# A change to a kernel

A Trainium2 kernel in raw Bass. Each change is traced through the code before it is run; then its result is given, and at the end why.

## The inputs

From the reference program:

~~~python
D_MODEL = 1024
BATCH = 1
SEQ = 512
DEPTH = 2
DEC_BATCH = 8
DEC_SEQ = 4
PAST_LEN = 1024
PAGE_SIZE = 128
N_AB_LAYERS = (DEPTH + 1) // 2
N_C_LAYERS = DEPTH // 2
N_HEADS_A = 8
HEAD_DIM_A = 64
ATTN_W = N_HEADS_A * HEAD_DIM_A
MOBA_BLOCK = 256
MOBA_TOPK = 3
Q_CHUNK = 32
CONV_CH = D_MODEL // 2
CONV_W = 3
IN_AB = 3 * ATTN_W + 3 * CONV_CH
CHUNK_C = 128
N_GROUPS_C = 8
C_WIDTH = D_MODEL
C_GROUP = C_WIDTH // N_GROUPS_C
D_FF = 4 * D_MODEL
EPS = 1e-6
kernel_name = "moba_shortconv_gmlp_hybrid_step"
_drawn_inputs = setup_inputs
def setup_inputs(seed: int = 0) -> dict:
    key = jax.random.key(seed)
    ks = jax.random.split(key, 24)
    n_pages = PAST_LEN // PAGE_SIZE
    n_used = DEC_BATCH * n_pages
    n_pool = n_used + n_used // 4
    page_table = jax.random.permutation(ks[0], n_pool)[:n_used].reshape(DEC_BATCH, n_pages).astype(jnp.int32)
    def nrm(k, shape, scale=1.0):
        return jax.random.normal(k, shape, jnp.float32) * scale
    return {
        "x_prompt": nrm(ks[1], (BATCH, SEQ, D_MODEL)),
        "x_sample": nrm(ks[2], (DEC_BATCH, DEC_SEQ, D_MODEL)),
        "cache_k": nrm(ks[3], (N_AB_LAYERS, n_pool, PAGE_SIZE, N_HEADS_A, HEAD_DIM_A)),
        "cache_v": nrm(ks[4], (N_AB_LAYERS, n_pool, PAGE_SIZE, N_HEADS_A, HEAD_DIM_A)),
        "state_conv": nrm(ks[5], (N_AB_LAYERS, DEC_BATCH, CONV_W - 1, CONV_CH)),
        "page_table": page_table,
        "c_prompt": nrm(ks[6], (BATCH, D_MODEL)),
        "c_sample": nrm(ks[7], (DEC_BATCH, D_MODEL)),
        "norm_g": 1.0 + nrm(ks[8], (DEPTH, 2, D_MODEL), 0.02),
        "w_ada": nrm(ks[9], (DEPTH, D_MODEL, 6 * D_MODEL), D_MODEL ** -0.5),
        "b_ada": nrm(ks[10], (DEPTH, 6 * D_MODEL), 0.02),
        "w_in_ab": nrm(ks[11], (N_AB_LAYERS, D_MODEL, IN_AB), D_MODEL ** -0.5),
        "conv_w": nrm(ks[12], (N_AB_LAYERS, CONV_W, CONV_CH), CONV_W ** -0.5),
        "w_out_ab": nrm(ks[13], (N_AB_LAYERS, ATTN_W + CONV_CH, D_MODEL), (ATTN_W + CONV_CH) ** -0.5),
        "w_in_c": nrm(ks[14], (N_C_LAYERS, D_MODEL, 2 * C_WIDTH), D_MODEL ** -0.5),
        "g_v": 1.0 + nrm(ks[15], (N_C_LAYERS, C_WIDTH), 0.02),
        "w_s": nrm(ks[16], (N_C_LAYERS, N_GROUPS_C, CHUNK_C, CHUNK_C), CHUNK_C ** -0.5),
        "b_s": 1.0 + nrm(ks[17], (N_C_LAYERS, N_GROUPS_C, CHUNK_C), 0.02),
        "w_out_c": nrm(ks[18], (N_C_LAYERS, C_WIDTH, D_MODEL), C_WIDTH ** -0.5),
        "w_ff1": nrm(ks[19], (DEPTH, D_MODEL, D_FF), D_MODEL ** -0.5),
        "w_ff2": nrm(ks[20], (DEPTH, D_FF, D_MODEL), D_FF ** -0.5),
        "g_final": 1.0 + nrm(ks[21], (D_MODEL,), 0.02),
    }
def setup_inputs(seed=0):
    import zlib
    import numpy as np
    out = dict(_drawn_inputs(seed))
    spreads = {}
    factors = {'g_v': 2.883, 'b_s': 7.503, 'g_final': 2.733}
    for name, (base, spread) in spreads.items():
        noise = np.random.default_rng([zlib.crc32(name.encode()), seed]).standard_normal(out[name].shape)
        drawn = base * np.exp(spread * noise) if base else spread * noise
        out[name] = __import__('jax').numpy.asarray(drawn.astype(out[name].dtype))
    for name, factor in factors.items():
        out[name] = (out[name] * factor).astype(out[name].dtype)
    return out
~~~

## The kernel

This version passes the check below. Parts that the changes do not touch are left out, as marked.

~~~python
import concourse.bass as bass
from concourse import mybir
from contextlib import ExitStack
import numpy as np
D = 1024
KC = D // 128
NH, HD = 8, 64
SEQ = 512
NB, NT = 8, 4
PAGE, NPAGES = 128, 8
PAST = PAGE * NPAGES
POOL_PAGES = 80
HALF = 256 + 16
LA = 3
WSLOTS = 4
EPS = 1e-6
SCALE = HD ** -0.5
NEG = -1e30
T_AB, T_OUT, T_FF0, T_C, T_OUTC, T_FF1, T_END = 0, 24, 32, 96, 112, 120, 184
def trunk_kernel(nc, a, out):
    f32, f32r, i32 = mybir.dt.float32, mybir.dt.float32r, mybir.dt.int32
    ALU = mybir.AluOpType
    ACT = mybir.ActivationFunctionType
    AX = mybir.AxisListType
    ds = bass.ds
    top = [16512]
    def place(name, shape, dt=f32, at=None):
        size = 4 * int(np.prod(shape[1:]))
        if at is None:
            at = top[0]
            top[0] += (size + 31) // 32 * 32
        return nc.alloc_sbuf_tensor_at(name, shape, dt, offset=at)
    raw = place("raw_panels", [128, 2, KC, 256])
    w_hi = place("w_hi", [128, WSLOTS, KC, 128], f32r)
    w_lo = place("w_lo", [128, WSLOTS, KC, 128], f32r)
    x = place("x_resid", [128, KC, 2, HALF])
# ... lines 37 to 119 left out
    P = place("P", [128, 2, 1280], at=S0 + 2048)
    PT = place("PT", [128, 1280], at=S0 + 12288)
# ... lines 122 to 131 left out
    with ctx:
        G = [ctx.enter_context(nc.psum_tensor(f"gemm{i}", [128, 2, 512], f32)) for i in range(2)]
        XA = ctx.enter_context(nc.psum_tensor("aux_ps", [128, 2, 512], f32))
        ST = ctx.enter_context(nc.psum_tensor("stat_ps", [128, 2, 512], f32))
        AP, TP = XA[:, 0, :], XA[:, 1, :]
        def sem(name):
            return ctx.enter_context(nc.semaphore(name))
        raw_in = [sem("raw_in0"), sem("raw_in1")]
        hi_done, lo_done = sem("hi_done"), sem("lo_done")
        unit_done = sem("unit_done")
        psum_free = sem("psum_free")
        res_tmp, relu_r, relu_hi, hid_rdy = sem("res_tmp"), sem("relu_r"), sem("relu_hi"), sem("hid_rdy")
        ada0_in = [sem(f"ada0_in{k}") for k in range(KC)]
# ... lines 145 to 175 left out
        BANKS = [G[0][:, 0, :], G[0][:, 1, :], G[1][:, 0, :], G[1][:, 1, :]]
        def bt(ap):
            return ap.rearrange("p h (b t) -> p h b t", t=NT)
        def per_row(rows):
            return rows.rearrange("p (h b) -> p h b", h=2).unsqueeze(3).broadcast_to([128, 2, 4, NT])
        def tok(buf, c, tt):
            return buf[:, c, tt // 2, 128 * (tt % 2):128 * (tt % 2) + 128]
        QOFF = [0, 128, 384, 768]
        VB = [XA[:, :, :], ST[:, :, :]]
        SCB = [BANKS[2][:, 0:128], BANKS[3][:, 0:256], BANKS[2][:, 128:512], AP]
        PTO = [0, 512, 896, 1152]
        PTB = [TP, ST[:, 0, 0:384], BANKS[3][:, 256:512], ST[:, 0, 384:512]]
        OUTB = ST[:, 1, :]
        KTB = [BANKS[2], BANKS[3], TP]
        PTT = [TP, BANKS[2], BANKS[3]]
        TMA = [AP, TP, ST[:, 0, :], ST[:, 1, :]]
        TMB = [BANKS[2], BANKS[3], ST[:, 0, :], ST[:, 1, :], TP, ST[:, 0, :], ST[:, 1, :], TP]
        TMB_USED = {5: 3, 6: 4, 7: 5}
        SD_EXP, SD_P, SD_O2, SD_STEPS = 17, 19, 22, 30
        SD0 = UD0 = HR0 = 1
        MAX_STEPS, NRM_STEPS = 6, 5
        HALF_AT = {0: 2, 1: 3, 2: 4, 3: 5, 5: 6, 6: 7}
        CV_STEPS = 14
        N_STORES = 2 + 2 + 4 + 4 + 2 + 1
        N_CONST = 12
        ADA0 = [ada_w[:, 0, :], ada_w[:, 1, :]] + [ada_h[:, i, :] for i in range(4)] + [ada_b[:, i, :] for i in range(2)]
        KV_OUT = 4
        MIX = [0, 1, 4, 2, 5, 6, 7, 3]
        def mix_src(c):
            return ab[:, c, :, :] if c < 4 else ab[:, 8 + c, :, :]
        block = ctx.enter_context(nc.Block())
        @block.sync
        def _(sp):
# ... lines 209 to 216 left out
            sp.dma_start(vec_rows2[:, :], a["conv_w"].rearrange("l w (c n) -> (l w c) n", n=128)).then_inc(vec_in, 16)
            def load_panel(p, slot, src, wait=True):
                if wait:
                    sp.wait_ge(lo_done, 2 * p - 2)
                sp.dma_start(raw[:, slot, :, :], src).then_inc(raw_in[slot], 16)
            def two_panels(p, view, col, rows=None):
                for s in range(2):
                    src = view[:, :, ds(col + 256 * s, 256)] if rows is None else view[:, ds(rows, KC), ds(col + 256 * s, 256)]
                    load_panel(p + s, s, src)
# ... lines 226 to 238 left out
            def load_pages(m0, cache):
                _, page = nc.values_load_multi_w_load_instructions(pages_ix[0:1, ds(m0, 8)], engines=(mybir.EngineType.SP,),
                                                                   min_val=0, max_val=POOL_PAGES - 1)
                for s in range(8):
                    sp.wait_ge(page_free, m0 + s + 1)
                    sp.dma_start(kv_ring[:, s, :],
                                 a[cache][0].rearrange("a p h d -> a p (h d)")[ds(page[s], 1), :, :]
                                 .rearrange("a p n -> (a p) n")).then_inc(pg_in[s], 16)
# ... lines 247 to 256 left out
            def load_ff(layer, p0):
                with sp.Fori(0, 4) as b:
                    with sp.Fori(0, 2) as i:
                        two_panels(p0 + 8 * b + 2 * i, ff1_v[layer], 1024 * b + 512 * i)
                    with sp.Fori(0, 2) as i:
                        two_panels(p0 + 8 * b + 4 + 2 * i, ff2_v[layer], 512 * i, rows=KC * b)
            load_ff(0, T_FF0 // 2)
            for part, col in ((0, D), (4, 0)):
                with sp.Fori(0, 2) as i:
                    two_panels(T_C // 2 + part + 2 * i, panel["in_c"], col + 512 * i)
            with sp.Fori(0, 2) as i:
                two_panels(T_OUTC // 2 + 2 * i, panel["out_c"], 512 * i)
            load_ff(1, T_FF1 // 2)
            for tt in range(4):
                sp.wait_ge(fin["y"], tt + 1)
# ... lines 272 to 277 left out
        def _(pool):
            def load_ada(c, slot, src):
                pool.wait_ge(ada_used, c - 1)
                pool.dma_start(ada_w[:, slot, :], src).then_inc(ada_in[slot], 16)
            ada_v = [a["w_ada"][l].rearrange("(k p) (g n) -> g p k n", p=128, n=2048) for l in range(2)]
            def add_squares(s, m):
                pool.wait_ge(s["sq"], m + 1)
                if m > 1:
                    pool.wait_ge(s["acc"], m - 1)
                nc.gpsimd.tensor_tensor(ssq[:, :, :], ssq[:, :, :], sq[:, m % 2, :, :], ALU.add).then_inc(s["acc"], 1)
# ... lines 288 to 328 left out
            def did(ins):
                n[0] += 1
                ins.then_inc(cv, 1)
            def after():
                pool.wait_ge(cv, n[0])
            def smp(ap):
                return ap.rearrange("p (h b) t -> p h b t", h=2)
# ... lines 336 to 363 left out
            for ch in range(4):
                pool.wait_ge(psum_free, 2 + 21 + ch)
                did(nc.gpsimd.tensor_tensor(ab[:, 12 + ch, :, :], ab[:, 16 + ch, :, :], ab[:, 12 + ch, :, :], ALU.mult))
            pool.wait_ge(cv_ev, 2)
# ... lines 368 to 399 left out
            for c in range(KC):
                pool.wait_ge(psum_free, 2 + T_END - KC + c + 1)
                if c >= 2:
                    pool.wait_ge(fin["tp"], c - 1)
                nc.gpsimd.tensor_copy(x_smp[:, c % 2, :].rearrange("p (h n) -> p h n", h=2), x[:, c, :, 256:272]).then_inc(fin["smp"], 1)
        @block.scalar
        def _(act):
            A = nc.scalar.activation
            def split_hi(u):
                q, s = u
                act.wait_ge(raw_in[(s // 2) % 2], 16 * q + 16)
                if not (isinstance(q, int) and 4 * q + s < 4):
                    act.wait_ge(unit_done, UD0 + 4 * q + s - 3)
                A(w_hi[:, s, :, :], raw[:, (s // 2) % 2, :, 128 * (s % 2):128 * (s % 2) + 128], ACT.Copy).then_inc(hi_done, 1)
            def ahead(q, s):
                return (q + (s + LA) // 4, (s + LA) % 4)
            def step_copy(q, s, idx, dst=None):
                t = 4 * q + s
                split_hi(ahead(q, s))
                copy_out(t, s % 2, ab if dst is None else dst, idx)
            def copy_out(t, slot, dst, idx):
                act.wait_ge(unit_done, UD0 + t + 1)
                A(dst[:, ds(idx, 1), :, :], G[slot][:, :, 0:HALF].unsqueeze(1), ACT.Copy).then_inc(psum_free, 1)
            def step_relu(q, s, j, m):
                t = 4 * q + s
                split_hi(ahead(q, s))
                act.wait_ge(unit_done, UD0 + t + 1)
                act.wait_ge(psum_free, t + 1)
                A(rel[:, s % 2, :, :], G[s % 2][:, :, 0:HALF], ACT.Relu).then_inc(relu_r, 1)
                act.wait_ge(relu_r, j + 1)
                A(hid_hi[:, ds(m, 1), :, :], rel[:, s % 2, :, :].unsqueeze(1), ACT.Square).then_inc(relu_hi, 1)
            def step_none(q, s):
                split_hi(ahead(q, s))
            def ada_copy(g):
                act.wait_ge(ada_used, 8 * g + 8)
                act.wait_ge(ada_tp, g)
                A(ada_sb[:, :], AP[:, :], ACT.Copy).then_inc(ada_copied, 1)
            def square(s, m):
                if m == 0:
                    A(ssq[:, :, :], x[:, m, :, :], ACT.Square).then_inc(s["sq"], 1)
                    return
                if m >= 3:
                    act.wait_ge(s["acc"], m - 2)
                A(sq[:, m % 2, :, :], x[:, m, :, :], ACT.Square).then_inc(s["sq"], 1)
            def norm_rstd(s):
                act.wait_ge(s["st"], 1)
                A(lnt[:, :, :], ST[:, :, 0:HALF], ACT.Ln, bias=eps_t[:, 0:1], scale=1.0 / D).then_inc(s["rs"], 1)
                act.wait_ge(s["rs"], 1)
                A(rstd[:, :, :], lnt[:, :, :], ACT.Exp, scale=-0.5).then_inc(s["rs"], 1)
            def resid_and_squares(T, s, at=None):
                for m in range(KC):
                    t = T + m
                    if at and m in at:
                        at[m]()
                    step_none(t // 4, t % 4)
                    if m >= 1:
                        act.wait_ge(psum_free, 2 + t)
                        square(s, m - 1)
                act.wait_ge(psum_free, 2 + T + KC)
                square(s, KC - 1)
            def norm_apply(nn, between=None):
# ... lines 461 to 527 left out
            def exps(h):
                act.wait_ge(a_max, MAX_STEPS * (h + 1))
                for i in range(4):
                    sl = P[:, h % 2, QOFF[i]:QOFF[i] + 128 * (i + 1)]
                    A(sl, sl, ACT.Exp, bias=pm[:, h % 2, 4 + i:5 + i], scale=SCALE,
                      accum_out=pm[:, h % 2, 8 + i:9 + i]).then_inc(a_exp, 1)
            def mix(n0, n1):
                for c in MIX[n0:n1]:
                    if c >= 4:
                        act.wait_ge(cv, 4 * CV_STEPS + c - 3)
                    else:
                        act.wait_ge(a_out, c + 1)
                    A(h_hi[:, c, :, :], mix_src(c), ACT.Copy).then_inc(mix_hi, 1)
# ... lines 541 to 566 left out
            def token_chunk(c):
                act.wait_ge(fin["tp"], c + 1)
                A(y_all[:, 0:4, 128 * c:128 * c + 128], VB[c % 2][:, 0, :].rearrange("p (t n) -> p t n", t=4), ACT.Copy)
                A(y_all[0:32, 4, 128 * c:128 * c + 128], VB[c % 2][0:32, 1, 0:128], ACT.Copy)
                if c:
                    act.wait_ge(fin["sq"], c)
                for tt in range(5):
                    m = 128 if tt < 4 else 32
                    src = VB[c % 2][:, 0, 128 * tt:128 * tt + 128] if tt < 4 else VB[c % 2][0:32, 1, 0:128]
                    ins = A(fin_junk[0:m, tt, :], src, ACT.Square, scale=D ** -0.5, accum_out=fin_ss[0:m, c, tt:tt + 1])
                ins.then_inc(fin["sq"], 1)
            def ff(layer, T0, s_next=None):
                J = 32 * layer
                q0 = T0 // 4
                def up(b, ada):
                    for s in range(8):
                        if s == 7 and ada:
                            ada_copy(3 + b)
                        step_relu(q0 + 4 * b + s // 4, s % 4, J + 8 * b + s, s)
                def up_short(b):
                    with act.Fori(0, 2) as i:
                        for s in range(4):
                            step_relu(q0 + 4 * b + i, s, J + 8 * b + 4 * i + s, 4 * i + s)
                def down(b):
                    with act.Fori(0, 2) as i:
                        for s in range(4):
                            step_none(q0 + 4 * b + 2 + i, s)
                ada = layer == 0
                up(0, ada)
                down(0)
                with act.Fori(1, 3) as b:
                    up(b, True) if ada else up_short(b)
                    down(b)
                up_short(3)
                if layer == 0:
                    resid_and_squares(T0 + 56, s_next)
                    return
                act.wait_ge(fin["zero"], 1)
                for m in range(KC):
                    t = T0 + 56 + m
                    if t + LA < T_END:
                        step_none(t // 4, t % 4)
                    if m >= 1:
                        token_chunk(m - 1)
                token_chunk(KC - 1)
            norm_rstd(norm[1])
            norm_apply(1)
            ff(0, T_FF0, norm[2])
            norm_rstd(norm[2])
            norm_apply(2)
            for t in range(T_C, T_C + 8):
                step_copy(t // 4, t % 4, t - T_C, dst=v_T)
            act.wait_ge(psum_free, 2 + T_C + 8)
            A(v_smp[:, :, :].rearrange("p c (h n) -> p c h n", h=2), v_T[:, :, :, 256:272], ACT.Copy).then_inc(v_rows, 1)
            def v_rms(tt):
                m = 128 if tt < 4 else 32
                act.wait_ge(v_pe, tt + 1)
                if tt:
                    act.wait_ge(v_act, 3 * tt)
                A(junk[0:m, :], VB[tt % 2][0:m, :, :].rearrange("p a n -> p (a n)"), ACT.Square,
                  accum_out=vst[0:m, 0, tt:tt + 1]).then_inc(v_act, 1)
                act.wait_ge(v_act, 3 * tt + 1)
                A(vst[0:m, 1, tt:tt + 1], vst[0:m, 0, tt:tt + 1], ACT.Ln, bias=eps_t[0:m, 0:1], scale=1.0 / D).then_inc(v_act, 1)
                act.wait_ge(v_act, 3 * tt + 2)
                A(vst[0:m, 2, tt:tt + 1], vst[0:m, 1, tt:tt + 1], ACT.Exp, scale=-0.5).then_inc(v_act, 1)
            for tt in (0, 1):
                v_rms(tt)
            step_none((T_C + 8) // 4, 0)
            for tt in (2, 3, 4):
                v_rms(tt)
            for m in range(8):
                if m:
                    step_none((T_C + 8 + m) // 4, m % 4)
                act.wait_ge(psum_free, 2 + T_C + 8 + m + 1)
                A(hid_hi[:, m, :, :], gated[:, :, :], ACT.Copy).then_inc(g_hi, 1)
            act.wait_ge(out_done, 16 * N_STORES)
            resid_and_squares(T_OUTC, norm[3])
            norm_rstd(norm[3])
            norm_apply(3)
            ff(1, T_FF1)
            act.wait_ge(fin["rs"], 1)
            A(fin_r[:, 1, :], fin_r[:, 0, :], ACT.Ln, bias=eps_t[:, 0:1]).then_inc(fin["rs"], 1)
# ... lines 649 to 651 left out
        def _(dve):
            V = nc.vector
            def split_lo(u):
                q, s = u
                dve.wait_ge(hi_done, 4 * q + s + 1)
                V.tensor_tensor(w_lo[:, s, :, :], raw[:, (s // 2) % 2, :, 128 * (s % 2):128 * (s % 2) + 128],
                                w_hi[:, s, :, :].bitcast(f32), ALU.subtract).then_inc(lo_done, 1)
            def ahead(q, s):
                return (q + (s + LA) // 4, (s + LA) % 4)
            def step_copy(q, s):
                split_lo(ahead(q, s))
            def step_relu(q, s, j, m):
                t = 4 * q + s
                split_lo(ahead(q, s))
                dve.wait_ge(relu_r, j + 1)
                dve.wait_ge(hid_rdy, HR0 + j)
                V.scalar_tensor_tensor(ffv[:, :, :], G[s % 2][:, :, 0:HALF], 0.0, rel[:, s % 2, :, :],
                                       ALU.max, ALU.mult).then_inc(psum_free, 1)
                dve.wait_ge(psum_free, t + 3)
                dve.wait_ge(relu_hi, j + 1)
                V.tensor_tensor(hid_lo[:, ds(m, 1), :, :], ffv[:, :, :].unsqueeze(1),
                                hid_hi[:, ds(m, 1), :, :].bitcast(f32), ALU.subtract).then_inc(hid_rdy, 1)
            def step_resid(q, s, r, m, gate, last=False):
# ... lines 675 to 677 left out
                dve.wait_ge(unit_done, UD0 + t + 1)
                dve.wait_ge(psum_free, t + 2)
                V.tensor_tensor(bt(rtmp[:, :, :]), bt(gs[s % 2]),
                                per_row(adaT[:, ds(gate + m, 1), 1:9].rearrange("p a r -> p (a r)")), ALU.mult).then_inc(res_tmp, 1)
# ... lines 682 to 685 left out
                xs = x[:, ds(m, 1), :, 256:272].rearrange("p a h n -> p (a h) n")
                V.tensor_tensor(xs, xs, rtmp[:, :, :], ALU.add).then_inc(psum_free, 1)
            def ada_turn(g):
                dve.wait_ge(ada_tp, g + 1)
                for m in range(4):
                    ins = V.tensor_tensor(
                        adaT[:, ds(16 * g, 16), :].rearrange("p (j m) r -> p j m r", m=4)[:, :, m, :],
                        TP[:, 128 * m:128 * m + 128].rearrange("p (j r) -> p j r", j=4)[:, :, 0:9],
                        vec[:, ds(16 * g, 16)].rearrange("p (j m) -> p j m", m=4)[:, :, m].unsqueeze(2).broadcast_to([128, 4, 9]),
                        ALU.add)
                ins.then_inc(ada_T, 1)
# ... lines 697 to 705 left out
                def front(c):
                    if c >= 2:
                        dve.wait_ge(s["hf"], c - 1)
                        dve.wait_ge(s["s1"], c - 1)
                    V.tensor_tensor(uu[:, c % 2, :, :], x[:, c, :, :], rstd[:, :, :], ALU.mult).then_inc(s["u"], 1)
# ... lines 711 to 739 left out
            for t in range(12):
                step_copy(t // 4, t % 4)
                if t == 9:
                    ada_turn(1)
            dve.wait_ge(psum_free, 2 + 12)
            V.memset(q_bd[:, :, :], 0.0).then_inc(qz, 1)
            dve.wait_ge(qz, 1)
            with dve.Fori(0, 2) as g:
                base = SD0 + SD_STEPS * g
                n = [0]
                def did(ins):
                    n[0] += 1
                    ins.then_inc(sd, 1)
                def after():
                    dve.wait_ge(sd, base + n[0])
# ... lines 755 to 763 left out
                def two_blocks(i):
                    did(V.tensor_reduce(sm[:, 2 * i:2 * i + 2], ST[:, i, :].rearrange("p (b n) -> p b n", b=2), AX.X, ALU.add))
                    did(V.scalar_tensor_tensor(s_sb[:, 512 * i:512 * i + 512].rearrange("p (b n) -> p b n", b=2),
                                               k_row[:, :].unsqueeze(1).broadcast_to([128, 2, 256]), slope_row[:, 0:1],
                                               ST[:, i, :].rearrange("p (b n) -> p b n", b=2), ALU.mult, ALU.add))
                for quarter in range(4):
                    for m in range(8 * quarter + 1, 8 * quarter + 8, 2):
# ... lines 771 to 844 left out
            def normalise(h):
                hp = h % 2
                dve.wait_ge(a_exp, 4 * h + 4)
                V.reciprocal(pm[:, hp, 12:16], pm[:, hp, 8:12]).then_inc(a_nrm, 1)
                dve.wait_ge(a_nrm, NRM_STEPS * h + 1)
                for i in range(4):
                    sl = P[:, hp, QOFF[i]:QOFF[i] + 128 * (i + 1)]
                    V.tensor_scalar(sl, sl, pm[:, hp, 12 + i:13 + i], None, ALU.mult).then_inc(a_nrm, 1)
# ... lines 853 to 875 left out
            def ff(layer, T0, R0):
                J = 32 * layer
                q0 = T0 // 4
                gate = 48 * layer + 40
                def up(b, ada):
                    for s in range(8):
                        step_relu(q0 + 4 * b + s // 4, s % 4, J + 8 * b + s, s)
                    if ada:
                        ada_turn(3 + b)
                def up_short(b):
                    with dve.Fori(0, 2) as i:
                        for s in range(4):
                            step_relu(q0 + 4 * b + i, s, J + 8 * b + 4 * i + s, 4 * i + s)
                def down(b):
                    with dve.Fori(0, 2) as i:
                        for s in range(4):
                            step_resid(q0 + 4 * b + 2 + i, s, R0 + 8 * b + 4 * i + s, 4 * i + s, gate)
                ada = layer == 0
                up(0, ada)
                down(0)
                with dve.Fori(1, 3) as b:
                    up(b, True) if ada else up_short(b)
                    down(b)
                up_short(3)
                for m in range(KC):
                    step_resid(q0 + 14 + m // 4, m % 4, R0 + 24 + m, m, gate, last=T0 + 56 + m + LA >= T_END)
            norm_apply(1, 3)
            ff(0, T_FF0, 8)
            dve.wait_ge(w_pe, 1)
            for half in range(2):
                V.tensor_tensor(ws_T[:, 4 * half:4 * half + 4, :], XA[:, half, :].rearrange("p (g t) -> p g t", g=4),
                                tri[:, :].unsqueeze(1).broadcast_to([128, 4, 128]), ALU.mult).then_inc(w_dve, 1)
            norm_apply(2, 4)
            for t in range(T_C, T_C + 8):
                step_copy(t // 4, t % 4)
            dve.wait_ge(w_pe, 2)
            V.tensor_tensor(ws_blk[:, :, :].rearrange("p g (b t) -> p g b t", t=NT),
                            AP[0:32, 0:32].rearrange("p (g t) -> p g t", t=NT).unsqueeze(2).broadcast_to([32, 8, 8, NT]),
                            blk_mask[:, :].rearrange("p (b t) -> p b t", t=NT).unsqueeze(1).broadcast_to([32, 8, 8, NT]),
                            ALU.mult).then_inc(w_dve, 1)
            dve.wait_ge(gm_in, 32)
            def v_norm(tt):
                m = 128 if tt < 4 else 32
                dve.wait_ge(v_act, 3 * tt + 3)
                dst = vn[:, tt, :] if tt < 4 else vns[:, :]
                V.scalar_tensor_tensor(dst, VB[tt % 2][0:m, :, :].rearrange("p a n -> p (a n)"), vst[0:m, 2, tt:tt + 1],
                                       gv_row[0:m, :], ALU.mult, ALU.mult).then_inc(v_dve, 1)
            def gate(g):
                dve.wait_ge(g_pe, g + 1)
                V.tensor_tensor(gate_s[:, g % 2, :, 0:256].rearrange("p h (a n) -> p h a n", n=128),
                                VB[g % 2][:, 0, :].rearrange("p (h a n) -> p h a n", h=2, a=2),
                                bs_row[:, g, :].unsqueeze(1).unsqueeze(1).broadcast_to([128, 2, 2, 128]), ALU.add).then_inc(g_s, 1)
                V.tensor_tensor(bt(gate_s[:, g % 2, :, 256:272]),
                                VB[g % 2][:, 1, 0:32].rearrange("p (h b t) -> p h b t", h=2, t=NT),
                                bs_row[:, g, 0:NT].unsqueeze(1).unsqueeze(1).broadcast_to([128, 2, 4, NT]), ALU.add).then_inc(g_s, 1)
            for tt in (0, 1):
                v_norm(tt)
            split_lo(ahead((T_C + 8) // 4, 0))
            for tt in (2, 3, 4):
                v_norm(tt)
            gate(0)
            for m in range(8):
                t = T_C + 8 + m
                if m:
                    split_lo(ahead(t // 4, m % 4))
                dve.wait_ge(unit_done, UD0 + t + 1)
                dve.wait_ge(g_s, 2 * m + 2)
                if m:
                    dve.wait_ge(g_lo, m)
                V.tensor_tensor(gated[:, :, :], G[m % 2][:, :, 0:HALF], gate_s[:, m % 2, :, :], ALU.mult).then_inc(psum_free, 1)
                dve.wait_ge(g_hi, m + 1)
                V.tensor_tensor(hid_lo[:, m, :, :], gated[:, :, :], hid_hi[:, m, :, :].bitcast(f32),
                                ALU.subtract).then_inc(g_lo, 1)
                if m < 7:
                    gate(m + 1)
            for m in range(KC):
                step_resid(T_OUTC // 4 + m // 4, m % 4, 40 + m, m, 48 + 16)
            norm_apply(3, 6)
            V.memset(fin_ss[:, :, :], 0.0).then_inc(fin["zero"], 1)
            ff(1, T_FF1, 48)
            dve.wait_ge(fin["sq"], KC)
            V.tensor_reduce(fin_r[:, 0, :], fin_ss[:, :, :].rearrange("p c t -> p t c"), AX.X, ALU.add).then_inc(fin["rs"], 1)
            dve.wait_ge(fin["g"], 16)
            dve.wait_ge(fin["rs"], 3)
            for tt in range(5):
                m = 128 if tt < 4 else 32
                V.scalar_tensor_tensor(y_all[0:m, tt, :], y_all[0:m, tt, :], fin_r[0:m, 2, tt:tt + 1], gf_row[0:m, :],
                                       ALU.mult, ALU.mult).then_inc(fin["y"], 1)
        @block.tensor
        def _(pe):
            mm, tr = nc.tensor.matmul, nc.tensor.transpose
            def products(t, s, slot, k, rhs_hi, rhs_lo, first, last):
                for w, r in ((w_hi, rhs_hi), (w_hi, rhs_lo), (w_lo, rhs_hi)):
                    for half in range(2):
                        ins = mm(G[slot][:, half, 0:HALF], w[:, s, k, :], r[:, k, half, :],
                                 start=(first and w is w_hi and r is rhs_hi), stop=(last and w is w_lo))
                if last:
                    ins.then_inc(unit_done, 1)
            def unit(q, s, rhs_hi, rhs_lo, wait_k=None, slot=None, korder=range(KC)):
                t = 4 * q + s
                pe.wait_ge(lo_done, t + 1)
                pe.wait_ge(psum_free, t + 1 if slot is None else t + 2)
                for n, k in enumerate(korder):
                    if wait_k:
                        wait_k(n)
                    products(t, s, s % 2 if slot is None else slot, k, rhs_hi, rhs_lo, n == 0, n == KC - 1)
            def pair(q, rhs_hi, rhs_lo, wait_k, korder=range(KC)):
                t = 4 * q
                pe.wait_ge(lo_done, t + 2)
                pe.wait_ge(psum_free, t + 2)
                for n, k in enumerate(korder):
                    wait_k(n)
                    for s in range(2):
                        products(t + s, s, s, k, rhs_hi, rhs_lo, n == 0, n == KC - 1)
            def ada_chunk(g, k, first=False):
                pe.wait_ge(ada_in[k % 2], 64 * (g - 1) + 16 * (k // 2) + 16)
                if k == 0:
                    pe.wait_ge(ada_copied, g)
                for j in range(4):
                    ins = mm(AP[32 * j:32 * j + 32, :], cT[:, k, :], ada_w[:, k % 2, 512 * j:512 * j + 512],
                             start=(k == 0), stop=(k == KC - 1))
                ins.then_inc(ada_used, 1)
            def ada_turn(g):
                pe.wait_ge(ada_copied, g + 1)
                pe.wait_ge(ada_T, g)
                for m in range(4):
                    ins = tr(TP[:, 128 * m:128 * m + 128], ada_sb[:, 128 * m:128 * m + 128], ident[:, :])
                ins.then_inc(ada_tp, 1)
            def norm_stats(s):
                pe.wait_ge(s["acc"], 6)
                pe.wait_ge(s["sq"], 7)
                for half in range(2):
                    mm(ST[:, half, 0:HALF], ones[:, :], ssq[:, half, :], start=True, stop=False)
                pe.wait_ge(s["sq"], 8)
                for half in range(2):
                    ins = mm(ST[:, half, 0:HALF], ones[:, :], sq[:, 1, half, :], start=False, stop=True)
                ins.then_inc(s["st"], 1)
            pe.sem_inc(psum_free, 2)
            pe.sem_inc(page_free, 8)
            pe.sem_inc(unit_done, UD0)
            pe.sem_inc(hid_rdy, HR0)
            pe.sem_inc(sd, SD0)
            pe.wait_ge(c_in, 48)
            for k in range(KC):
                ins = tr(AP[:, 9 * k:9 * k + 9], c_rows[:, 128 * k:128 * k + 128], ident[0:9, 0:9])
            ins.then_inc(pe_c, 1)
            pe.wait_ge(x_in, 80)
            for c in range(KC):
                if c >= 2:
                    pe.wait_ge(x_cp, c - 1)
                    pe.wait_ge(x_cs, c - 1)
                for tt in range(4):
                    tr(G[c % 2][:, 0, 128 * tt:128 * tt + 128], x_tok[:, tt, 128 * c:128 * c + 128], ident[:, :])
                tr(G[c % 2][:, 1, 0:32], xs_tok[:, 128 * c:128 * c + 128], ident[0:32, 0:32]).then_inc(pe_x, 1)
            pe.wait_ge(vec_in, 48)
            tr(TP[:, 0:128], vec_rows[:, :], ident[:, :])
            tr(TP[:, 128:140], vec_rows2[:, :], ident[0:12, 0:12]).then_inc(pe_vec, 1)
            pe.wait_ge(dve_init, 3)
            pe.wait_ge(dve_c, 3)
            for k in range(KC):
                pe.wait_ge(ada0_in[k], 16)
                for j in range(4):
                    ins = mm(AP[32 * j:32 * j + 32, :], cT[:, k, :], ADA0[k][:, 512 * j:512 * j + 512],
                             start=(k == 0), stop=(k == KC - 1))
                ins.then_inc(ada_used, 1)
                if k == 4:
                    norm_stats(norm[0])
            pe.wait_ge(dve_vec, 1)
            ada_turn(0)
            def from_norm(n):
                return lambda k: pe.wait_ge(norm[n]["h"], k + 1)
            def with_ada(g, T, rhs_hi, rhs_lo, wait_k, korder=range(KC), at=((0, 1), (2,), (3,), (4,), (5,), (6,), (7,))):
                for c in at[0]:
                    ada_chunk(g, c)
                pair(T // 4, rhs_hi, rhs_lo, wait_k, korder)
                for s in range(2, 8):
                    for c in at[s - 1]:
                        ada_chunk(g, c)
                    unit(T // 4 + s // 4, s % 4, rhs_hi, rhs_lo, None, None, korder)
                ada_turn(g)
            pair(0, h_hi, h_lo, from_norm(0))
            for t in range(2, 12):
                if t < 10:
                    ada_chunk(1, t - 2)
                unit(t // 4, t % 4, h_hi, h_lo)
                if t == 9:
                    ada_turn(1)
            pe.wait_ge(psum_free, 2 + 12)
            pe.wait_ge(ada_T, 2)
            for i in range(4):
                c0, g = (8, i) if i < 2 else (4, i - 2)
                for ch in range(4):
                    ins = tr(TMA[i][0:16, 128 * ch:128 * ch + 128], ab[:, c0 + ch, g, 256:272], ident[:, :])
                ins.then_inc(tma_pe, 1)
            pe.wait_ge(tma_ev, 4)
            with pe.Fori(0, 2) as g:
                def quarter_scores(quarter):
                    pe.wait_ge(kt_act, 16 * g + 4 * quarter + 4)
                    pe.wait_ge(kt_dve, 16 * g + 4 * quarter + 4)
                    cols = slice(256 * (quarter % 2), 256 * (quarter % 2) + 256)
                    for pr in range(4):
                        for b in range(4):
                            ins = mm(ST[32 * b:32 * b + 32, quarter // 2, cols], q_bd[:, pr, 32 * b:32 * b + 32],
                                     kT[:, pr, b, :], start=(pr == 0), stop=(pr == 3))
                    ins.then_inc(s_pe, 1)
                for n in range(32):
                    slot = n % 8
                    pe.wait_ge(pg_in[slot], 128 * g + 16 * (n // 8) + 16)
                    if n >= 3:
                        pe.wait_ge(kt_act if n % 2 else kt_dve, 16 * g + (n - 3) // 2 + 1)
                    for pr in range(4):
                        ins = tr(KTB[n % 3][:, 128 * pr:128 * pr + 128], kv_ring[:, slot, 128 * pr:128 * pr + 128],
                                 ident[:, :])
                    ins.then_inc(page_free, 1)
                    if n == 1:
                        pe.wait_ge(q_rdy, g + 1)
                        pe.wait_ge(sd, SD0 + SD_STEPS * g)
                        for pr in range(4):
                            mm(AP[:, 0:16], q_bd[:, pr, :], ab[:, 4 + pr, ds(g, 1), 256:272].rearrange("p a n -> p (a n)"),
                               start=(pr == 0), stop=(pr == 3))
                    if n > 8 and n % 8 == 2:
                        quarter_scores(n // 8 - 1)
                quarter_scores(3)
                unit(3 + g, 0, h_hi, h_lo, slot=0)
                pe.wait_ge(sd, SD0 + SD_STEPS * g + SD_P)
                for n in range(9):
                    if n >= 3:
                        pe.wait_ge(p_act, 9 * g + n - 2)
                    if n < 8:
                        tr(PTT[n % 3][:, 0:128], s_sb[:, 128 * n:128 * n + 128], ident[:, :]).then_inc(p_pe, 1)
                    else:
                        tr(PTT[n % 3][0:16, 0:128], s_sb[:, PAST:], ident[:, :]).then_inc(p_pe, 1)
                pe.wait_ge(p_act, 9 * g + 9)
                mm(AP, pT_own[:, :], v_own[:, ds(g, 1), :].rearrange("p a n -> p (a n)"), start=True, stop=False,
                   skip_group_check=True)
                def v_page(n):
                    slot, j, b = n % 8, n // 4, n % 4
                    mm(AP[32 * b:32 * b + 32, :], pT[:, j, 32 * b:32 * b + 32], kv_ring[:, slot, :],
                       start=False, stop=(j == 7), skip_group_check=True).then_inc(page_free, 1)
                def v_quad(n0):
                    for n in range(n0, n0 + 4):
                        pe.wait_ge(pg_in[n % 8], 128 * g + 64 + 16 * (n // 8) + 16)
                    for n in range(n0, n0 + 4):
                        v_page(n)
                v_quad(0)
                v_quad(4)
                unit(3 + g, 1, h_hi, h_lo, lambda k: v_quad(8 + k) if k % 4 == 0 else None, slot=0)
                unit(3 + g, 2, h_hi, h_lo, lambda k: v_quad(16 + k) if k % 4 == 0 else None, slot=0)
                v_quad(24)
                v_quad(28)
                unit(3 + g, 3, h_hi, h_lo, slot=0)
                pe.wait_ge(sd, SD0 + SD_STEPS * g + SD_O2)
                tr(TP[:, 0:128], o2[:, :, :].rearrange("p a d -> p (a d)"), ident[:, :]).then_inc(o2_pe, 1)
            for i in range(8):
                if i == 4:
                    pe.wait_ge(sd, SD0 + 2 * SD_STEPS)
                    pe.wait_ge(st_in, 16)
                    for ch in range(4):
                        ins = tr(AP[:, 16 * ch:16 * ch + 16], st_rows[:, 128 * ch:128 * ch + 128], ident[0:16, 0:16])
                    ins.then_inc(cv_pe, 1)
                if i in TMB_USED:
                    pe.wait_ge(tmb_ev, TMB_USED[i])
                for ch in range(4):
                    ins = tr(TMB[i][:, 128 * ch:128 * ch + 128], tok(ab, (4 if i < 4 else 8) + ch, i % 4), ident[:, :])
                ins.then_inc(tmb_pe, 1)
            pe.wait_ge(cv_ev, 1)
            def scores(h):
                rows, pr = slice(64 * (h % 2), 64 * (h % 2) + 64), h // 2
                if h:
                    pe.wait_ge(a_max, MAX_STEPS * (h - 1) + 5)
                for i in (0, 2, 3, 1):
                    q = tok(ab, pr, i)[rows, :]
                    if i == 1 and h >= 2:
                        pe.wait_ge(a_ev, 2 * (h - 2) + 1)
                    if i < 2:
                        ins = mm(SCB[i], q, ab[rows, 4 + pr, 0, 0:128 * (i + 1)], start=True, stop=True)
                    elif i == 2:
                        mm(SCB[i][:, 0:256], q, ab[rows, 4 + pr, 0, 0:256], start=True, stop=True)
                        mm(SCB[i][:, 256:384], q, ab[rows, 4 + pr, 1, 0:128], start=True, stop=True)
                    else:
                        mm(SCB[i], q, ab[rows, 4 + pr, :, 0:256], start=True, stop=True)
                ins.then_inc(a_s, 1)
            def half_unit(h):
                s, k0 = h // 2, KC // 2 * (h % 2)
                if k0 == 0:
                    pe.wait_ge(lo_done, 20 + s + 1)
                    pe.wait_ge(psum_free, 20 + s + 2)
                for k in range(k0, k0 + KC // 2):
                    products(20 + s, s, 0, k, h_hi, h_lo, k == 0, k == KC - 1)
            scores(0)
            half_unit(0)
            scores(1)
            half_unit(1)
            pe.wait_ge(tmb_ev, 8)
            for h in range(NH):
                pe.wait_ge(a_nrm, NRM_STEPS * (h + 1))
                if h + 1 < NH:
                    pe.wait_ge(a_max, MAX_STEPS * (h + 1) + 5)
                for j in (1, 3, 2, 0):
                    for i in range(j, 4):
                        ins = tr(PTB[j][:, 128 * (i - j):128 * (i - j) + 128],
                                 P[:, h % 2, QOFF[i] + 128 * j:QOFF[i] + 128 * j + 128], ident[:, :])
                    ins.then_inc(a_tp, 1)
                if h + 2 < NH:
                    scores(h + 2)
                if h in HALF_AT:
                    half_unit(HALF_AT[h])
                pe.wait_ge(a_ev, 2 * h + 2)
                pe.wait_ge(a_ev2, 2 * h + 2)
                if h % 2 == 0 and h:
                    pe.wait_ge(a_out, h // 2)
                rows = slice(64 * (h % 2), 64 * (h % 2) + 64)
                for j in range(4):
                    ins = mm(OUTB[rows, 128 * j:512], v_tok[:, j, 64 * h:64 * h + 64], PT[:, PTO[j]:PTO[j] + 512 - 128 * j],
                             start=(j == 0), stop=(j == 3), skip_group_check=True)
                ins.then_inc(a_o, 1)
            pe.wait_ge(cv, 4 * CV_STEPS)
            for ch in range(4):
                ins = tr(TP[0:18, 128 * ch:128 * ch + 128], cv_state[:, ch, :], ident[:, :])
            ins.then_inc(cv_pe, 1)
            with_ada(2, T_OUT, h_hi, h_lo, lambda n: pe.wait_ge(mix_rdy, n + 1), MIX,
                     ((), (0, 1), (2,), (3, 4), (5,), (6,), (7,)))
            def token_turn(c, T):
                pe.wait_ge(psum_free, 2 + T + c + 1)
                if c >= 2:
                    pe.wait_ge(fin["sq"], c - 1)
                for tt in range(4):
                    tr(VB[c % 2][:, 0, 128 * tt:128 * tt + 128], tok(x, c, tt), ident[:, :])
                pe.wait_ge(fin["smp"], c + 1)
                ins = tr(VB[c % 2][0:32, 1, 0:128], x_smp[:, c % 2, :], ident[:, :])
                ins.then_inc(fin["tp"], 1)
            def ff(layer, T0, nn):
                J = 32 * layer
                q0 = T0 // 4
                def down(b):
                    def hid(k):
                        pe.wait_ge(hid_rdy, HR0 + J + 8 * b + k + 1)
                    with pe.Fori(0, 2) as i:
                        for s in range(4):
                            unit(q0 + 4 * b + 2 + i, s, hid_hi, hid_lo, hid if s == 0 else None)
                def up_ada(b):
                    for s in range(8):
                        ada_chunk(3 + b, s)
                        unit(q0 + 4 * b + s // 4, s % 4, h_hi, h_lo)
                    ada_turn(3 + b)
                def up(b):
                    with pe.Fori(0, 2) as i:
                        for s in range(4):
                            unit(q0 + 4 * b + i, s, h_hi, h_lo)
                if layer == 0:
                    with_ada(3, T0, h_hi, h_lo, from_norm(nn), at=((0, 1), (), (2,), (3,), (4, 5), (6,), (7,)))
                else:
                    pair(q0, h_hi, h_lo, from_norm(nn))
                    for s in range(2, 8):
                        unit(q0 + s // 4, s % 4, h_hi, h_lo)
                down(0)
                with pe.Fori(1, 3) as b:
                    up_ada(b) if layer == 0 else up(b)
                    down(b)
                up(3)
                if layer == 0:
                    down(3)
                    return
                for s in range(8):
                    unit(q0 + 14 + s // 4, s % 4, hid_hi, hid_lo,
                         (lambda k: pe.wait_ge(hid_rdy, HR0 + J + 24 + k + 1)) if s == 0 else None)
                    if s:
                        token_turn(s - 1, T0 + 56)
                token_turn(KC - 1, T0 + 56)
            norm_stats(norm[1])
            ff(0, T_FF0, 1)
            pe.wait_ge(ws_in, 16)
            pe.wait_ge(ada_T, 6)
            for g in range(8):
                ins = tr(XA[:, g // 4, 128 * (g % 4):128 * (g % 4) + 128], ws_raw[:, g, :], ident[:, :])
            ins.then_inc(w_pe, 1)
            norm_stats(norm[2])
            pair(T_C // 4, h_hi, h_lo, from_norm(2))
            pe.wait_ge(w_dve, 2)
            mm(AP[0:32, 0:32], rep4[:, :], ws_T[0:4, :, 0:4], start=True, stop=True).then_inc(w_pe, 1)
            for s in range(2, 8):
                unit(T_C // 4 + s // 4, s % 4, h_hi, h_lo)
            pe.wait_ge(psum_free, 2 + T_C + 8)
            pe.wait_ge(w_dve, 3)
            def v_turn(tt):
                if tt >= 2:
                    pe.wait_ge(v_dve, tt - 1)
                if tt == 4:
                    pe.wait_ge(v_rows, 1)
                for ch in range(KC):
                    m = 128 if tt < 4 else 32
                    src = tok(v_T, ch, tt) if tt < 4 else v_smp[:, ch, :]
                    ins = tr(VB[tt % 2][0:m, ch // 4, 128 * (ch % 4):128 * (ch % 4) + 128], src, ident[:, :])
                ins.then_inc(v_pe, 1)
            def spatial(g):
                pe.wait_ge(v_dve, 5)
                if g >= 2:
                    pe.wait_ge(g_s, 2 * (g - 1))
                for tt in range(4):
                    mm(VB[g % 2][:, 0, 128 * tt:128 * tt + 128], vn[:, tt, 128 * g:128 * g + 128], ws_T[:, g, :],
                       start=True, stop=True)
                mm(VB[g % 2][:, 1, 0:32], vns[:, 128 * g:128 * g + 128], ws_blk[:, g, :], start=True, stop=True).then_inc(g_pe, 1)
            v_turn(0)
            v_turn(1)
            q0 = (T_C + 8) // 4
            unit(q0, 0, h_hi, h_lo, lambda k: v_turn(2) if k == 4 else None)
            unit(q0, 1, h_hi, h_lo, lambda k: v_turn(3 + k // 4) if k % 4 == 0 else None)
            spatial(0)
            for m in range(2, 8):
                spatial(m - 1)
                if m == 7:
                    spatial(7)
                unit(q0 + m // 4, m % 4, h_hi, h_lo)
            def gated_rdy(k):
                pe.wait_ge(g_lo, k + 1)
            pair(T_OUTC // 4, hid_hi, hid_lo, gated_rdy)
            for s in range(2, 8):
                unit(T_OUTC // 4 + s // 4, s % 4, hid_hi, hid_lo)
            norm_stats(norm[3])
            ff(1, T_FF1, 3)
def kernel(x_prompt, x_sample, cache_k, cache_v, state_conv, page_table, c_prompt, c_sample, norm_g, w_ada, b_ada,
           w_in_ab, conv_w, w_out_ab, w_in_c, g_v, w_s, b_s, w_out_c, w_ff1, w_ff2, g_final):
    import numpy as _np
    import concourse.bacc as _bacc
    from concourse import mybir as _mybir
    from concourse.bass_utils import run_bass_kernel_spmd as _run
    f = _np.float32
    p = _np.arange(128)
    c = _np.arange(512)
    slope = _np.exp2(-8.0 * _np.arange(1, NH + 1) / NH)
    row_b, row_h, row_t = p // 32, p // 4 % 8, p % 4
    own = _np.arange(16)
    own_d = row_t[:, None] - own[None, :] % 4
    own_ok = (own[None, :] // 4 == row_b[:, None]) & (own_d >= 0)
    r32 = _np.arange(32)
    consts = {
        "k_ident": _np.eye(128),
        "k_dist": _np.where(c[None, :] - 384 <= p[:, None], c[None, :] - 384 - p[:, None], NEG),
        "k_head_mask": c[None, :] // HD == row_h[:, None],
        "k_own_bias": _np.where(own_ok, -own_d * slope[row_h][:, None] / SCALE, NEG),
        "k_row": _np.broadcast_to(_np.arange(256) - 255, (128, 256)),
        "k_slope_row": (slope[row_h] / SCALE)[:, None],
        "k_past_off": -(PAST + row_t[:, None] - 256 * _np.arange(4)[None, :] - 255) * slope[row_h][:, None] / SCALE,
        "k_slopes": _np.broadcast_to(slope / SCALE, (128, NH)),
        "k_rank4": _np.broadcast_to(_np.arange(1, 5), (128, 4)),
        "k_rep4": r32[None, :] % 4 == _np.arange(4)[:, None],
        "k_blk_mask": r32[:, None] // 4 == r32[None, :] // 4,
        "k_tri": p[:, None] <= p[None, :],
    }
    arrays = {n: _np.ascontiguousarray(v.astype(f)) for n, v in consts.items()}
    pt = _np.asarray(page_table).reshape(2, 4, 4, 2)
    k_order = pt.transpose(0, 2, 1, 3).reshape(2, 32)
    v_order = pt.reshape(2, 4, 8).transpose(0, 2, 1).reshape(2, 32)
    arrays["page_order"] = _np.ascontiguousarray(_np.concatenate([k_order, v_order], 1).reshape(1, 128))
    given = dict(x_prompt=x_prompt, x_sample=x_sample, cache_k=cache_k, cache_v=cache_v, state_conv=state_conv,
                 c_prompt=c_prompt, c_sample=c_sample, norm_g=norm_g, w_ada=w_ada, b_ada=b_ada, w_in_ab=w_in_ab,
                 conv_w=conv_w, w_out_ab=w_out_ab, w_in_c=w_in_c, g_v=g_v, w_s=w_s, b_s=b_s, w_out_c=w_out_c,
                 w_ff1=w_ff1, w_ff2=w_ff2, g_final=g_final)
    for n, v in given.items():
        arrays[n] = _np.ascontiguousarray(v)
    nc = _bacc.Bacc("TRN2", target_bir_lowering=False, num_devices=1)
    a = {n: nc.dram_tensor("in_" + n, v.shape, _mybir.dt.from_np(v.dtype), kind="ExternalInput").ap()
         for n, v in arrays.items()}
    shapes = [("y_prompt", (1, SEQ, D)), ("y_sample", (NB, NT, D)),
              ("k_prompt", (1, SEQ // PAGE, PAGE, NH, HD)), ("v_prompt", (1, SEQ // PAGE, PAGE, NH, HD)),
              ("conv_prompt", (1, 1, 2, D // 2)),
              ("k_sample", (1, NB, NT, NH, HD)), ("v_sample", (1, NB, NT, NH, HD)),
              ("conv_sample", (1, NB, 2, D // 2)), ("cv_sample", (1, NB, NT, D))]
    out = {n: nc.dram_tensor("out_" + n, s, _mybir.dt.float32, kind="ExternalOutput").ap() for n, s in shapes}
    trunk_kernel(nc, a, out)
    r = _run(nc, [{"in_" + n: v for n, v in arrays.items()}], core_ids=[0])
    return tuple(r.results[0]["out_" + n] for n, _ in shapes)
~~~

## The check

Each version is built for the chip and then run in the instruction-level simulator with its race detector on. The run must end, and the outputs must be finite and agree with the reference within bounds. A version can fail by a data race, a semaphore race, a deadlock, NaN or inf, wrong values, a read of memory that it has not written, or a refusal by the build. The simulator fills memory that was never written with NaN and refuses most reads of bytes that still belong to an earlier tile. The race detector takes semaphore waits and drains, with what follows from them, as order. Queue order serves between TensorE's matmuls and transposes, except in the row-tile case below; on another engine it does not order a compute instruction's write after an earlier compute instruction's read, whatever the distance. It also counts as data races, when nothing orders them, two engines on one PSUM bank and 32-partition quadrant, reads included; two matmuls from different row tiles of one tiling mode into one bank and quadrant; and two Pool instructions in which different Q7 cores both read or both write the same 16 partitions, the cores being counted from each operand's start partition. A wait on an engine's compute instruction covers its earlier compute instructions. Most reads of SBUF or PSUM bytes last written under another tensor's name are refused, padding included.

## Change 1, to the kernel above

~~~diff
--- before.py
+++ after.py
@@ -1010,6 +1010,12 @@
                 for half in range(2):
                     ins = mm(ST[:, half, 0:HALF], ones[:, :], sq[:, 1, half, :], start=False, stop=True)
                 ins.then_inc(s["st"], 1)
+            def keep_streaming(t):
+                pe.wait_ge(lo_done, t + 1)
+                pe.wait_ge(psum_free, t + 2)
+                for _ in range(36):
+                    mm(G[0][:, 0, 0:240].rearrange("p (a n) -> p a n", a=2), w_hi[:, 0, 0, :], w_hi[:, 0, 1:3, 0:120],
+                       start=True, stop=True)
             pe.sem_inc(psum_free, 2)
             pe.sem_inc(page_free, 8)
             pe.sem_inc(unit_done, UD0)
@@ -1243,6 +1249,7 @@
                         token_turn(s - 1, T0 + 56)
                 token_turn(KC - 1, T0 + 56)
             norm_stats(norm[1])
+            keep_streaming(T_FF0)
             ff(0, T_FF0, 1)
             pe.wait_ge(ws_in, 16)
             pe.wait_ge(ada_T, 6)
@@ -1250,6 +1257,7 @@
                 ins = tr(XA[:, g // 4, 128 * (g % 4):128 * (g % 4) + 128], ws_raw[:, g, :], ident[:, :])
             ins.then_inc(w_pe, 1)
             norm_stats(norm[2])
+            keep_streaming(T_C)
             pair(T_C // 4, h_hi, h_lo, from_norm(2))
             pe.wait_ge(w_dve, 2)
             mm(AP[0:32, 0:32], rep4[:, :], ws_T[0:4, :, 0:4], start=True, stop=True).then_inc(w_pe, 1)
@@ -1292,6 +1300,7 @@
             for s in range(2, 8):
                 unit(T_OUTC // 4 + s // 4, s % 4, hid_hi, hid_lo)
             norm_stats(norm[3])
+            keep_streaming(T_FF1)
             ff(1, T_FF1, 3)
 def kernel(x_prompt, x_sample, cache_k, cache_v, state_conv, page_table, c_prompt, c_sample, norm_g, w_ada, b_ada,
            w_in_ab, conv_w, w_out_ab, w_in_c, g_v, w_s, b_s, w_out_c, w_ff1, w_ff2, g_final):
~~~

### Trace

1. Hunk 1 defines `keep_streaming(t)`: waits `lo_done >= t + 1` and `psum_free >= t + 2`, then 36 matmuls from `w_hi` slot 0 into columns 0:240 of `G[0]` bank 0. Hunks 2 to 4 call it after `norm_stats` of norms 1, 2 and 3, with t = 32, 96 and 120. No increment is added and nothing is removed.

2. Operand legality. Stationary `w_hi[:, 0, 0, :]` is [128, 128] f32r. Moving `w_hi[:, 0, 1:3, 0:120]` is [128, 2, 120] f32r, inner run contiguous, KC = 8 so 1:3 is in range. The output is 240 fp32 columns viewed as [128, 2, 120], 960 bytes inside one 2 KiB bank. Multi-dimensional moving operands already occur, as in `mm(SCB[i], q, ab[rows, 4 + pr, :, 0:256]`. Both operands use the declared f32r tensor that ACT writes as f32r, so there is no dtype mix. Nothing here is refusable by a stated rule.

3. Who wrote slot 0? 32, 96 and 120 are all 0 mod 4, so slot 0 holds unit t. For t = 32 the wait is `lo_done >= 33`. DVE's 33rd `split_lo` first does `dve.wait_ge(hi_done, 4 * q + s + 1)` = 33, so ACT's write of all of `w_hi[:, 0]` is ordered before the read. The bytes are initialised under the same name.

4. Who overwrites slot 0 next? That is `split_hi` for unit 36, during ACT's step 33, after `act.wait_ge(unit_done, UD0 + 4 * q + s - 3)` = UD0 + 33. That value comes from the last matmul of unit 32, which PE issues after the 36 extra ones; the Trainium skill's tensor engine page says matmuls start and complete in program order. For t = 96 the same sum gives UD0 + 97, for t = 120 UD0 + 121. The extra reads are covered.

5. Is `G[0]` bank 0 free? `psum_free` starts at 2 and gains one per unit. At t = 32 the wait is 34, so units 0..31 are all evacuated. Units 24..31 end in step_resid with `V.tensor_tensor(xs, xs, rtmp[:, :, :], ALU.add).then_inc(psum_free, 1)`, after the `gs[s % 2]` read on DVE; part of that body is left out, yet a wait on a DVE instruction covers earlier DVE ones. The last `G[0]` reader, unit 30, is counted at 33. For t = 96 the value is 98, for 120 it is 122. Attention's `BANKS[2]`, `BANKS[3]` lie in `G[1]`.

6. Does another engine touch that bank while the 36 run? ACT does `norm_rstd` on `ST`, DVE the norm on SBUF, and before FF0's chunks the ada turn uses `AP`/`TP` in `XA`. At T_C, DVE's `ws_T` step reads `XA`. Those banks belong to other tensors. The unshown part of norm_apply is not guessed at; the shown `front` reads `x` and `rstd`.

7. Can the waits hang? `norm_stats` already waits for `sq` 8, and ACT's last square follows `act.wait_ge(psum_free, 2 + T + KC)`: 2 + 24 + 8 = 34, 2 + 88 + 8 = 98, 2 + 112 + 8 = 122. So each `psum_free` wait is met already. `lo_done` 33 comes from `ahead` of unit 29 (29 + 3 = 32), inside the previous residual group; 97 from unit 93, 121 from unit 117. None needs later PE work; the panel loads wait on earlier `lo_done` values only.

8. Semaphore ambiguity? Only DVE increments `lo_done`. `psum_free` has two incrementing engines over the kernel, but each increment follows its unit's `unit_done`, and the 35th cannot come before unit 32 runs, which follows the wait in PE order. The value at the wait is exactly 34. The same for 98 and 122.

9. Do stale results or bits leak? All 36 use `start=True`, leaving bits set in columns 0:240. The following `pair` on slot 0 opens with `start=(first and w is w_hi and r is rhs_hi)`, true at n = 0 for each half, clearing the bank's bits and overwriting 0:272. Columns 240:272 are overwritten as well. Contents of the dummy product are finite and never read. `ST`'s two-matmul group in `norm_stats` is in another bank and already closed.

10. PE neighbours: full 128-row operands, single row tile, so no row-tile conflict with the preceding `ones` matmuls or the following ones. No SBUF or PSUM allocation grows.

11. Weighing: no fault found. The riskiest new access is the `w_hi` slot 0 read, closed in front by `pe.wait_ge(lo_done, t + 1)` and behind by the `unit_done` wait in `split_hi`; the bank write is closed by `pe.wait_ge(psum_free, t + 2)`. The forecast is a pass.

Verdict before the run: it passes the check (chance of passing: 95 in 100).

### Result

The version passed the check. It also gave the right result on a Trainium2 chip.

## Why change 1 passed

A near version failed with a data race:

~~~text
PsumBankConflict: PSUM bank conflict (core 0): Activation READ(stat_ps) and the earlier PE WRITE(stat_ps) both use PSUM bank 6, partitions 0-31, and nothing orders them: the earlier instruction is PE instruction #2407 and engine Activation is only synchronized with PE instructions through #2388.
Prior Instruction I-8724 :  PE Matmult out=[dt.float32@stat_ps_set+272:[[1024, 128], [1, 240]]] in=[dt.float32r@w_hi_50_set+128:[[4096, 128], [128, 2], [1, 120]], dt.float32r@w_hi_50_set:[[4096, 128], [1, 128]]] start_tensor_calc=True stop_tensor_calc=True tile_size=(128, 128) tile_position=(0, 0) 
[cut]
~~~

From that version to this one:

~~~diff
--- before.py
+++ after.py
@@ -1013,6 +1013,7 @@
             def keep_streaming(t):
                 pe.wait_ge(lo_done, t + 1)
+                pe.wait_ge(psum_free, t + 2)
                 for _ in range(36):
-                    mm(ST[:, 0, 272:512].rearrange("p (a n) -> p a n", a=2), w_hi[:, 0, 0, :], w_hi[:, 0, 1:3, 0:120],
+                    mm(G[0][:, 0, 0:240].rearrange("p (a n) -> p a n", a=2), w_hi[:, 0, 0, :], w_hi[:, 0, 1:3, 0:120],
                        start=True, stop=True)
             pe.sem_inc(psum_free, 2)
~~~

The easiest place to break is the bank that the 36 extra matmuls write while ACT and DVE go on with the norm. Right after `norm_stats`, ACT reads `ST[:, :, 0:HALF]` in `norm_rstd`, held only by `act.wait_ge(s["st"], 1)`. That increment sits on the last statistics matmul and covers nothing PE issues later.

The near version wrote `ST[:, 0, 272:512]`. The message names an Activation read and PE instruction #2407 on bank 6, partitions 0-31, with ACT synchronized only through #2388. The columns were disjoint from 0:272. The check's rule, and the Trainium skill's PSUM page, go by bank and quadrant.

This version writes `G[0][:, 0, 0:240]`, which `norm_rstd` does not read. Earlier `G[0]` readers are finished by `pe.wait_ge(psum_free, t + 2)`: 34, 98 and 122. On printed lines that order likely holds already, because `norm_stats` waits for the eighth square and ACT squares it after the same counts; the move off `ST` is what removes the reported conflict. The version without the added wait is not run. The next reader waits for its unit, and `pair` restarts the bank with `start` on its first product, so the dummy values vanish.

The trace in hindsight. The forecast was right. Steps 5 and 6 decided it: step 5 shows the bank drained at 34, 98 and 122, and step 6 separates it from ACT's read of `ST`. Step 8 is false in "`psum_free` has two incrementing engines over the kernel": PE adds 2 with `pe.sem_inc(psum_free, 2)`, so there are three. The count of 34 already includes that 2, so the conclusion stands. Steps 5, 6 and 7 rested partly on the left-out bodies of `step_resid` and `norm_apply` and on the unprinted ACT call for T = 24. The pass settles, for the check, that nothing there touches `G[0]` unordered. The right result on the chip was reported separately.

To carry over. When filler matmuls are added after a semaphore-signalled result, check every reader of the whole PSUM bank they write, disjoint columns included, because the earlier increment does not cover them.
